# A change to a kernel

A Trainium2 kernel in Tile. Each change is traced through the code before it is run; then its result is given, and at the end why.

## The inputs

From the reference program:

~~~python
D_MODEL = 1024
BATCH = 1
SEQ = 256
DEPTH = 2
CTX_LEN = 256
GRID_W = 64
EPS = 1e-6
N_BRANCH = 4
BRANCH_W = 512
Q_BLOCK = 128
ROPE_BASE = 10000.0
MLA_HEADS = 8
MLA_NOPE = 64
MLA_ROPE = 32
MLA_V = 64
MLA_Q_RANK = 256
MLA_KV_RANK = 128
NA_HEADS = 8
NA_HEAD_DIM = 64
NA_WIN_R = 8
NA_WIN_C = 16
HY_WIDTH = 512
HY_ORDER = 2
HY_SHORT = 3
HY_EMB = 33
HY_FFN = 64
HY_TARGET = 1e-2
HY_FAST_DECAY_PCT = 0.3
HY_SLOW_DECAY_PCT = 1.5
GLA_HEADS = 4
GLA_DK = 64
GLA_DV = 128
GLA_GATE_RANK = 16
GLA_TAU = 16.0
GLA_CHUNK = 64
IN_TOTAL = (MLA_Q_RANK + MLA_KV_RANK + MLA_ROPE + MLA_HEADS * MLA_V
            + 4 * NA_HEADS * NA_HEAD_DIM + (HY_ORDER + 2) * HY_WIDTH
            + 2 * GLA_HEADS * GLA_DK + 2 * GLA_HEADS * GLA_DV + 2 * GLA_GATE_RANK
            + N_BRANCH * D_MODEL)
Z_NAMES = ('mla_z', 'na_z', 'hy_z', 'gla_z')
kernel_name = 'hybrid_parallel_mla_na_hyena_gla'
~~~

The reference program's inputs, by name, type and shape:

~~~text
x: float32 [1, 256, 1024]
c: float32 [1, 1024]
ctx: float32 [1, 256, 1024]
c_ctx: float32 [1024]
ada_w: float32 [2, 1024, 3072]
ada_b: float32 [2, 3072]
pre_g: float32 [2, 1024]
post_g: float32 [2, 1024]
w_in: float32 [2, 1024, 10688]
mla_q_norm: float32 [2, 256]
mla_w_uq: float32 [2, 256, 768]
mla_kv_norm: float32 [2, 128]
mla_w_ukv: float32 [2, 128, 1024]
na_rpb: float32 [2, 8, 15, 31]
hy_conv_w: float32 [2, 3, 1536]
hy_conv_b: float32 [2, 1536]
hy_pe_w1: float32 [2, 33, 64]
hy_pe_b1: float32 [2, 64]
hy_pe_freq: float32 [2, 2, 64]
hy_pe_w2: float32 [2, 64, 64]
hy_pe_b2: float32 [2, 64]
hy_pe_w3: float32 [2, 64, 2048]
hy_skip: float32 [2, 2, 512]
gla_wg2: float32 [2, 2, 16, 256]
gla_bg: float32 [2, 2, 256]
gla_norm: float32 [2, 128]
w_branch: float32 [2, 4, 512, 1024]
w_out: float32 [2, 1024, 1024]
~~~

## The kernel

This version passes the check below. Parts that the changes do not touch are left out, as marked.

~~~python
import math
from contextlib import ExitStack, nullcontext
import numpy as np
import concourse.bass as bass
import concourse.tile as tile
from concourse import mybir
F32 = mybir.dt.float32
F32R = mybir.dt.float32r
U8 = mybir.dt.uint8
AF = mybir.ActivationFunctionType
ALU = mybir.AluOpType
AX = mybir.AxisListType
P = 128
D = 1024
KT = D // P
# ... lines 16 to 19 left out
GRID_W = 64
EPS = 1e-6
CHUNK = 64
# ... lines 23 to 36 left out
    for name, at in (
        [(z, _start(z)) for z in Z_NAMES]
        + [(f"na_{c}", _start("na_qkv") + 512 * i) for i, c in enumerate("qkv")]
        + [(f"hy_{c}", _start("hy_proj") + 512 * i) for i, c in enumerate(("x1", "x2", "u"))]
        + [("gla_qk", _start("gla_qk")), ("gla_v", _start("gla_v"))]
        + [(f"merge{i}", _start("merge") + 512 * i) for i in range(8)]
# ... lines 43 to 53 left out
PAR = {}
# ... lines 55 to 60 left out
def _constants():
# ... lines 62 to 76 left out
    lo, hi = math.log(1e-2) / 1.5, math.log(1e-2) / 0.3
# ... lines 78 to 90 left out
    sc = 96.0 ** -0.5
# ... lines 92 to 96 left out
    same = a // CHUNK == b // CHUNK
    out["causal"] = np.stack([same & (a <= b), same & (a >= b)], axis=1).astype(f32)
    return out
def _pieces(w, k, n):
    b, rows, cols = w.shape
    return w.reshape(b, rows // (k * P), k, P, cols // n, n).transpose(0, 4, 1, 3, 2, 5).reshape(b, -1)
def _layout(x, c, ctx, c_ctx, ada_w, ada_b, pre_g, post_g, w_in, mla_q_norm, mla_w_uq, mla_kv_norm, mla_w_ukv, na_rpb,
            hy_conv_w, hy_conv_b, hy_pe_w1, hy_pe_b1, hy_pe_freq, hy_pe_w2, hy_pe_b2, hy_pe_w3, hy_skip, gla_wg2, gla_bg,
            gla_norm, w_branch, w_out):
    L = DEPTH
# ... lines 107 to 128 left out
    put("sel", np.stack([(np.arange(P) % 32 == v)[None].repeat(L, 0) for v in range(2)], axis=2))
    put("q_norm", mla_q_norm.reshape(L, 2, P).transpose(0, 2, 1))
    put("kv_norm", mla_kv_norm.reshape(L, 1, P).transpose(0, 2, 1))
# ... lines 132 to 137 left out
    put("b2", np.concatenate([hy_pe_b2, hy_pe_b2], axis=1)[:, :, None])
    put("f2", np.concatenate([hy_pe_freq[:, 1]] * 2, axis=1)[:, :, None])
    d["par"] = par
    perm = np.concatenate([np.arange(8, 16), np.arange(0, 8), np.arange(24, 32), np.arange(16, 24)])
# ... lines 142 to 145 left out
    d["w_uq"] = mla_w_uq[:, :, np.concatenate(qcols)].reshape(L, 2, P, 1024).transpose(0, 2, 1, 3)
    kv = np.arange(1024).reshape(8, 128)
    d["w_ukv"] = mla_w_ukv[:, :, np.concatenate([kv[:, :64].ravel(), kv[:, 64:].ravel()])]
# ... lines 149 to 152 left out
    bias = np.full((L, 8, 4, GRID_W, 4, GRID_W), f32(-1e30))
    for r in range(4):
        for rr in range(4):
            bias[:, :, r, :, rr, :] = np.where(inside, na_rpb[:, :, rr - r + 7][:, :, dcol], f32(-1e30))
    d["na_bias"] = bias.reshape(L, 8, 2, P, 256).transpose(0, 1, 3, 2, 4)
    d["w1"] = hy_pe_w1
    d["w2"] = np.concatenate([hy_pe_w2, hy_pe_w2], axis=2)
    d["w3"] = np.concatenate([hy_pe_w3, hy_pe_w3], axis=1)
    d["skip"] = hy_skip
# ... lines 162 to 168 stand in the diff
PI_C2 = float(np.float32(TWO_PI - PI_C1))
PI_C3 = float(np.float32(TWO_PI - PI_C1 - PI_C2))
PI_MAX = 3.1415925
MAGIC = 12582912.0
ADA_AT = (6.0, 8.0, 6.0, 11.0, 15.0, 17.0, 17.5, 19.5)
WAIT = {
    "ada_sum": (1.34, 0.38),
# ... lines 176 to 179 left out
    "norm_ab": (0.16, 0.79),
    "norm_step": (1.25, 0.61),
    "filt_in": (3.1, 4.0),
    "filt_sin1": (6.0, 15.54),
    "filt_sin2": (6.0, 4.8),
    "filt_w3": (4.0, 3.22),
    "filt_step": (0.5, 0.59),
    "filt_sum": (10.0, 11.8),
    "filt_norm": (7.2, 15.6),
# ... lines 189 to 194 stand in the diff
    "latents": (10.5, 12.0),
    "latents_out": (4.21, 0.7),
    "mla_keys": (1.6, 1.78),
    "mla_v": (0.32, 0.22),
    "mla_k": (0.8, 0.5),
    "mla_q": (0.25, 0.5),
    "mla_q_out": (1.7, 1.69),
# ... lines 202 to 218 left out
    "gla_keys": (6.0, 6.0),
    "gla_kT": (0.9, 1.07),
    "gla_at": (0.5, 0.5),
    "gla_scores": (6.1, 4.0),
    "gla_o": (2.0, 0.57),
    "merged": (4.6, 3.55),
    "merged_step": (0.48, 0.0),
# ... lines 226 to 232 stand in the diff
class Block:
    def __init__(self, ctx, tc, dram, out):
        self.tc, self.nc, self.d, self.out = tc, tc.nc, dram, out
        pool = lambda name, bufs, **kw: ctx.enter_context(tc.tile_pool(name=name, bufs=bufs, **kw))
        self.const = pool("const", 1)
        self.small = pool("small", 1)
        self.hp = pool("hp", 1)
        self.mg = pool("mg", 4)
        self.raw = pool("raw", 3)
        self.wp = pool("wp", 8)
# ... lines 243 to 245 left out
        self.tp = pool("tp", 15)
# ... lines 247 to 249 left out
        self.pa = pool("pa", 4, space=bass.MemoryType.PSUM)
        self.pt = pool("pt", 2, space=bass.MemoryType.PSUM)
# ... lines 252 to 256 left out
    def spawn(self, gen, prio):
        t = Task(gen, prio, self.clock)
        i = len(self.tasks)
        while i and self.tasks[i - 1].prio > prio:
            i -= 1
        self.tasks.insert(i, t)
        return t
    def drive(self):
        while self.tasks:
            go, soon = None, None
            for t in self.tasks:
# ... lines 268 to 271 left out
                if t.ready <= self.clock:
                    go = t
                    break
                soon = t.ready if soon is None else min(soon, t.ready)
            if go is None:
                assert soon is not None, "tasks wait for one another"
# ... lines 278 to 288 left out
    def wait(self, name):
        return WAIT[name][self.l]
    def name(self, base):
        self.n += 1
        return f"{base}_{self.n}"
    def S(self, base="s", shape=(P, 512)):
        return self.s.tile(list(shape), F32, tag="s", name=self.name(base))
    def T(self, base="t", shape=(P, 512)):
        return self.tp.tile(list(shape), F32, tag="t", name=self.name(base))
# ... lines 298 to 302 left out
    def pair(self, pool, base):
        tag = "s" if pool is self.s else "t"
        return [pool.tile([P, 512], F32R, tag=tag, name=self.name(base)) for _ in range(2)]
    def G(self, base, shape=(P, 512)):
        return self.gt.tile(list(shape), F32, tag="gt", name=self.name(base))
    def t(self, cols, base="tiny"):
        return self.tiny.tile([P, cols], F32, tag=f"t{cols}", name=self.name(base))
    def ps(self, pool, base, shape=(P, 512)):
        return pool.tile(list(shape), F32, tag="ps", name=self.name(base))
    def mul(self, eng, out, a, b):
        eng.tensor_tensor(out=out, in0=a, in1=b, op=ALU.mult)
    def add(self, eng, out, a, b):
        eng.tensor_tensor(out=out, in0=a, in1=b, op=ALU.add)
    def sub(self, eng, out, a, b):
        eng.tensor_tensor(out=out, in0=a, in1=b, op=ALU.subtract)
    def stt(self, out, a, s, b, op0, op1):
        self.nc.vector.scalar_tensor_tensor(out=out, in0=a, scalar=s, in1=b, op0=op0, op1=op1)
    def ts(self, out, a, s1, op0, s2=None, op1=None, eng=None):
        kw = {} if op1 is None else {"op1": op1}
        (eng or self.nc.vector).tensor_scalar(out=out, in0=a, scalar1=s1, scalar2=s2, op0=op0, **kw)
    def mm(self, out, lhsT, rhs, start=True, stop=True, skip=False, cost=None):
        self.nc.tensor.matmul(out, lhsT, rhs, start=start, stop=stop, skip_group_check=skip)
        if cost is None:
            cols = 1
            for w in rhs.shape[1:]:
                cols *= w
            cost = cols / 2400 if rhs.dtype == F32R else 4 * max(cols, 64) / 2400
        self.clock += cost
    def mm3(self, out, l, r, start, stop):
        self.mm(out, l[0], r[0], start, False, skip=True)
        self.mm(out, l[0], r[1], False, False, skip=True)
        self.mm(out, l[1], r[0], False, stop, skip=True)
# ... lines 335 to 340 stand in the diff
        nc.gpsimd.tensor_scalar(out=m, in0=ss, scalar1=scale, scalar2=EPS, op0=ALU.mult, op1=ALU.add)
        nc.gpsimd.tensor_tensor(out=r, in0=m, in1=self.mhalf[:, :cols], op=ALU.pow)
        return r
    def split(self, hi, lo, src, lo_eng=None):
        self.nc.scalar.copy(hi, src)
        self.sub(lo_eng or self.nc.vector, lo, src, hi.bitcast(F32))
    def piece(self, src, k, n, spare=False):
        nc = self.nc
        raw = self.raw.tile([P, 1024], F32, tag="raw", name=self.name("raw"))
        nc.sync.dma_start(raw[:, : k * n], src.rearrange("(p f) -> p f", p=P))
        out = []
        m = k * n // 2
        for f in range(2):
            if spare:
                hi, lo = (t[:, :m] for t in self.pair(self.s, "w"))
            else:
                hi, lo = (self.wp.tile([P, 512], F32R, tag=tag, name=self.name(tag))[:, :m] for tag in ("wh", "wl"))
            sl = slice(f * m, (f + 1) * m)
            nc.scalar.copy(hi, raw[:, sl])
            self.sub(nc.vector, lo, raw[:, sl], hi.bitcast(F32))
            out += [[t[:, i * n : i * n + n] for t in (hi, lo)] for i in range(k // 2)]
# ... lines 362 to 365 left out
    def w_tok(self, l, name):
        return self.rows([self.w_in(l, name, i, 2, 512) for i in range(4)])
# ... lines 368 to 371 left out
    def rows(halves):
# ... lines 373 to 384 left out
        ps = self.ps(self.pmm, base)
# ... lines 386 to 391 left out
        ps = self.ps(self.pmm, "pc")
# ... lines 393 to 400 left out
    def setup(self):
        nc, d = self.nc, self.d
        C = self.const
        cc = C.tile([P, KT, 2], F32, tag="cc", name="cc")
        nc.scalar.dma_start(cc, d["cc"])
        self.par = []
        self.mhalf = C.tile([P, 4], F32, tag="mhalf", name="mhalf")
# ... lines 408 to 413 left out
        nc.scalar.activation(th, cc, AF.Tanh, scale=0.5)
# ... lines 415 to 419 left out
    def load_first(self):
        nc, d = self.nc, self.d
        C = self.const
# ... lines 423 to 429 left out
    def setup_rest(self):
        nc, d = self.nc, self.d
        C = self.const
        self.kr_tab = C.tile([P, 2, 2, 32], F32, tag="kr_tab", name="kr_tab")
        nc.sync.dma_start(self.kr_tab, d["kr_tab"])
        self.causal = C.tile([P, 2, P], U8, tag="causal", name="causal")
# ... lines 436 to 443 left out
    def pp(self, l, name, i=0, rows=P):
        o, _ = PAR[name]
        return self.par[l][:rows, o + i : o + i + 1]
    def ada_load(self, l, part, j, half, tiles):
        src = self.d["ada_w"][l, part, j, half].rearrange("p k n -> p (k n)")
# ... lines 449 to 452 left out
    def ada_raw(self):
        return [self.raw.tile([P, 1024], F32, tag="raw", name=self.name("adaw"))]
# ... lines 455 to 457 left out
    def ada_sum(self, l, part, j, rows):
        nc = self.nc
        o, _ = PAR["sel"]
        sel = self.par[l][:, o : o + 2]
        ps = self.ps(self.pt, "adat")
# ... lines 463 to 471 left out
        dst = self.ab[l][:, :, part, 2 * j : 2 * j + 2]
# ... lines 473 to 477 left out
        return self.small.tile([P, 256], F32, tag=f"rows{i}", name=self.name("rows"))
    def ada_first(self, pieces):
        for j in range(4):
            yield 0
            for part in range(2):
# ... lines 483 to 486 left out
                rows = self.ada_rows(part)
# ... lines 488 to 491 left out
    def ada_rest(self):
        for l, part in ((0, 2), (1, 0), (1, 1), (1, 2)):
            for j in range(4):
                rows = self.ada_rows(j % 2)
                for half in range(2):
                    w = self.ada_load(l, part, j, half, self.ada_raw())
                    yield self.wait("ada_load")
                    ps = self.ps(self.pa, "ada")
                    self.ada_mm(half, w, ps, True, True)
                    if half:
                        self.add(self.nc.vector, rows, rows, ps[:, 0:256])
                    else:
                        self.nc.vector.tensor_copy(rows, ps[:, 0:256])
                    yield self.wait("ada_gap")
                self.ada_sum(l, part, j, rows)
            if l == 1 and part == 1:
                self.abq[1] = 4
    def gates(self, l, streams):
        nc, d = self.nc, self.d
        out = {s: [] for s in streams}
        for half in range(2):
            sl = slice(half * 512, half * 512 + 512)
            pg = self.T("pg")
            nc.gpsimd.dma_start(pg, d["post_g"][l : l + 1, sl].to_broadcast([P, 512]))
            for s in streams:
                g = self.S("gate")
                nc.gpsimd.dma_start(g, self.gate[l][1 - s : 2 - s, sl].to_broadcast([P, 512]))
                self.mul(nc.gpsimd, g, g, pg)
                out[s].append(g)
        return out
    def norm_in(self, l, s, xt):
        nc = self.nc
        yield self.wait("norm_first" if l == 0 else "norm")
        v = 1 - s
# ... lines 526 to 545 stand in the diff
            for kk in range(2):
# ... lines 547 to 552 stand in the diff
                if kk:
                    nc.scalar.activation(h32[:, kk, :], ps[:, kk, :], AF.Identity, scale=a, bias=b)
                else:
                    self.ts(h32[:, kk, :], ps[:, kk, :], a, ALU.mult, b, ALU.add)
            self.split(*self.hT(s, 2 * q, 0, 256, 2), h32, nc.vector if q % 2 else nc.gpsimd)
            self.hq[s] = q + 1
            yield self.wait("norm_step")
    def sin_of(self, ps, l, bn, fn):
# ... lines 561 to 563 left out
        self.ts(arg, ps, self.pp(l, bn), ALU.add, self.pp(l, fn), ALU.mult)
        self.ts(k, arg, 1.0 / TWO_PI, ALU.mult, MAGIC, ALU.add)
        self.ts(k, k, MAGIC, ALU.subtract)
        self.stt(r, k, -PI_C1, arg, ALU.mult, ALU.add)
        self.stt(arg, k, -PI_C2, r, ALU.mult, ALU.add)
        self.stt(r, k, -PI_C3, arg, ALU.mult, ALU.add)
        self.ts(r, r, PI_MAX, ALU.min, -PI_MAX, ALU.max)
# ... lines 571 to 580 left out
    def filter_in(self, l, n):
# ... lines 582 to 587 left out
        skip = (self.T if l else self.S)("skip")
# ... lines 589 to 596 left out
    def filters(self, l, loaded=None):
# ... lines 598 to 600 left out
        ps = self.ps(self.pa, "f1")
# ... lines 602 to 605 left out
        ps = self.ps(self.pa, "f2")
# ... lines 607 to 613 left out
        for n in range(2):
            f, ab = {}, {}
            win = win or self.window(self.T)
            skip, w3s = more[n] if more else self.filter_in(l, n)
            parts = []
            for dr in range(2):
                w3 = w3s[dr]
                hi, lo = self.F("w3h", F32R, "gh"), self.F("w3l", F32R, "gl")
# ... lines 622 to 645 left out
            sm = {}
# ... lines 647 to 651 left out
            for im in range(2):
                r = []
                for e in range(2):
                    ps = self.ps(self.pa, "hd")
                    self.mm(ps, self.dft[:, 2 * e + im, :], sm[e] if im == 0 else f[0, e])
                    t = self.F("hd")
                    self.mul(nc.vector, t, ps, rn)
                    r.append(t)
                    yield self.wait("filt_dft")
                if im == 0:
                    self.add(nc.gpsimd, r[0], r[0], skip)
                a = self.F("ha")
                self.add(nc.gpsimd, a, r[0], r[1])
                self.sub(nc.vector, r[0], r[0], r[1])
# ... lines 666 to 668 left out
    def zgate(self, l, name, outs, merge_tiles=False):
        nc = self.nc
        g = []
        lo = outs[0] * 256
        for ct in range(4):
            ps = yield from self.proj_chan(l, name, ct, outs)
            if merge_tiles:
                if ct % 2 == 0:
                    pair = self.M("zg")
                z = pair[:, ct % 2, :]
            else:
                z = self.S("zg")
            nc.scalar.activation(z[:, lo:], ps[:, lo:], AF.Tanh, scale=0.5)
            self.stt(z[:, lo:], z[:, lo:], 1.0, ps[:, lo:], ALU.add, ALU.mult)
            g.append(z)
# ... lines 684 to 728 stand in the diff
    def values(self, units, pts, v, ys, g, ct, s):
        yield lambda: all(u.done for u in units) and g() and self.filt_task.done
        py = self.ps(self.pa, "y")
        nb = 2 * len(pts[0])
        for b in range(nb):
            for h in range(2):
                self.mm(py[64 * h : 64 * h + 64, 0:256], v(b, ct * P + 64 * h, ct * P + 64 * h + 64), pts[h][b // 2][:, b % 2, :],
                        b == 0, b == nb - 1, cost=0.22)
        sl = slice(s * 256, s * 256 + 256)
        self.gated(ys, ct, py[:, 0:256], g()[ct][:, sl], sl)
        yield self.wait("values_out")
    def gated(self, ys, ct, src, g, sl):
        nc = self.nc
        y = self.T("y32")
        self.mul(nc.vector, y[:, sl], src, g)
        self.split(ys[0][ct][:, sl], ys[1][ct][:, sl], y[:, sl], nc.gpsimd)
    def latent_in(self, l, ws, streams, outs, lats):
        ps = {2 * s + i: self.ps(self.pa if s == 1 - l else self.pmm, "pa") for s in streams for i in range(2)}
        for tt, q in [(tt, q) for q in (0, 1) for tt in ps] + [(tt, q) for tt in ps for q in (2, 3)]:
# ... lines 748 to 751 left out
            for a, b in ((0, 448),) if l == 0 else ((0, 224), (224, 448)) if tt // 2 in outs else ((256, 448),):
                for kt in (2 * q, 2 * q + 1):
                    w = [t[:, a % n : a % n + b - a] for t in ws(a // n)(kt)]
                    self.mm3(ps[tt][:, a:b], self.hT(tt // 2, kt, tt % 2 * P, tt % 2 * P + P), w, kt == 0 and a != 224, kt == KT - 1)
            if q == 3:
                lats.append(self.spawn(self.latents(l, ps[tt], tt, tt // 2 in outs), 0))
    def latents(self, l, ps, tt, full):
        nc = self.nc
        s = tt // 2
        xt, kr, junk = self.T("xt"), self.T("kr"), self.T("junk")
        ss = self.t(2, "lss")
        if full:
            nc.scalar.activation(junk[:, 0:256], ps[:, 0:256], AF.Square, scale=1.0 / 16, accum_out=ss[:, 0:1])
# ... lines 765 to 772 stand in the diff
        if s == 1:
            v4 = lambda a: a.rearrange("p (h s e) -> p h s e", h=2, s=2)
            self.mul(nc.gpsimd, kr[:, 64:96], kr[:, 0:32], self.kr_tab[:, tt - 2, 0, :])
            self.mul(nc.gpsimd, v4(kr[:, 96:128]), v4(kr[:, 0:32])[:, :, ::-1, :], v4(self.kr_tab[:, tt - 2, 1, :]))
            self.add(nc.gpsimd, kr[:, 0:32], kr[:, 64:96], kr[:, 96:128])
# ... lines 778 to 794 stand in the diff
        lo = outs[0] * 256
        raw = self.ada_raw()[0]
        nc.sync.dma_start(raw, d["w_ukv"][l])
        wk = [self.pair(self.s, "wukv") for _ in range(2)]
        for i in (1, 0):
            self.split(*wk[i], raw[:, i * 512 : i * 512 + 512])
        tab = self.S("qtab", (P, 2, 256))
        nc.gpsimd.dma_start(tab, d["q_tab"])
        ks = [self.pair(self.s, "k") for _ in range(2)]
        for h, rows in ((0, slice(64, 128)), (1, slice(0, 64))):
            kh, kl = (t[rows, :] for t in ks[h])
            self.split(kh, kl, self.rotT[rows, :], nc.gpsimd)
        yield self.wait("mla_keys")
        v = []
        for tt in range(4):
            if tt % 2 == 0:
                pair = self.M("mlav")
            v.append(pair[:, tt % 2, :])
            ps = self.ps(self.pa, "mv")
            self.mm3(ps, [t[:, tt * P : tt * P + P] for t in self.ckvT], wk[1], True, True)
            nc.scalar.copy(v[tt], ps)
            yield self.wait("mla_v")
        def load_q(ct):
            raw = self.ada_raw()[0][:, 0:512]
            nc.sync.dma_start(raw.rearrange("p (b n) -> p b n", b=2), d["w_uq"][l, :, :, ct * 256 : ct * 256 + 256])
            return raw
        wq_next = load_q(0)
        for ct in range(4):
            wq = self.pair(self.tp, "wuq")
# ... lines 824 to 833 left out
            for h in range(2):
# ... lines 835 to 837 left out
                hi, lw = self.pair(self.tp, "q")
                q = self.T("q")
                if lo == 0:
                    sc = self.q_ctx[:, h : h + 1]
# ... lines 842 to 853 left out
        for tt in range(4):
# ... lines 855 to 858 left out
    def na_qk(self, l, outs, qs, ks):
        nc = self.nc
        lo = outs[0] * 256
        for ct in range(4):
            yield lambda: self.na_ct >= ct - 2
            for streams, dst, scale in ((outs, qs, 0.125), ((0, 1), ks, 1.0)):
                ps = yield from self.proj_chan(l, "na_q" if dst is qs else "na_k", ct, streams)
                a = streams[0] * 256
                hi, lw = self.pair(self.s, "qk")
# ... lines 868 to 870 left out
    def na(self, l, outs, qs, ks, v, g, ys):
        nc, d = self.nc, self.d
        for ct in range(4):
            self.na_ct = ct
            bias = []
# ... lines 876 to 883 left out
    def short_conv(self, l, which, ps, ct, outs, keep=False):
        nc = self.nc
        lo = outs[0] * 256
# ... lines 887 to 914 left out
    def hyena_gate(self, l, outs, g):
        lo = outs[0] * 256
# ... lines 917 to 923 left out
    def hyena(self, l, outs, u, x1, g2, ys):
        nc = self.nc
        for n in range(2):
            H = []
# ... lines 928 to 931 left out
            for s in outs:
                ua, ub = [], []
                for im in range(2):
                    po = self.ps(self.pa, "uo")
# ... lines 936 to 947 left out
                for k, uu in enumerate((ua, ub)):
                    e1, e2 = (nc.vector, nc.gpsimd) if k == 0 else (nc.vector, nc.vector)
                    hr, hi = H[2 * k], H[2 * k + 1]
# ... lines 951 to 973 left out
                else:
                    sl = slice(s * 256, s * 256 + 256)
                    for ct in range(4):
                        ps = self.ps(self.pt, "yc")
                        for e in range(2):
                            for im in range(2):
                                self.mm(ps[:, e * P : e * P + P], pq[e][im][:, ct * P : ct * P + P], self.dft[:, 4 + 2 * e + im, :],
# ... lines 981 to 983 left out
                        self.mul(nc.vector, tv(y[:, sl]), ps[:, 0:256].rearrange("p (e j) -> p e j", e=2), tv(g2[ct][:, sl]))
                        self.split(ys[0][ct][:, sl], ys[1][ct][:, sl], y[:, sl], nc.gpsimd)
# ... lines 986 to 988 left out
    def gla_in(self, l, outs):
        nc = self.nc
        lo = outs[0] * 256
        q, k = [], []
        for ct in range(4):
            ps = yield from self.proj_chan(l, "gla_qk", ct, outs if ct < 2 else (0, 1))
            t = self.S("gqk")
            if ct < 2:
                nc.scalar.activation(t[:, lo:], ps[:, lo:], AF.Copy, scale=0.125)
                q.append(t)
            else:
                nc.scalar.copy(t, ps)
                k.append(t)
        v = yield from self.tok_values(l, "gla_v")
        return q, k, v
    def gla(self, l, outs, qkv, g, ys):
# ... lines 1005 to 1018 stand in the diff
                self.ts(mx, ps, bg, ALU.add, 0.0, ALU.max)
                self.sub(nc.vector, mx, mn, mx)
                la[p, r], es[p, r] = mn, mx
                yield self.wait("gla_logit")
        last = None
        for f, bias in ((AF.Exp, 0.0), (AF.Ln, 1.0)):
            for e in es.values():
                with self.tc.issue_after(last) if last is not None else nullcontext():
                    i = nc.scalar.activation(e, e, f, bias=bias)
                last = i.ins if hasattr(i, "ins") else i
# ... lines 1029 to 1056 stand in the diff
            yield self.wait("gla_turn")
        yield self.wait("gla_out")
    def gla_dir(self, p, r, outs, la, q, k, v, o):
        nc = self.nc
        lo = outs[0] * 256
        flip = (lambda a: a) if r == 0 else (lambda a: a[:, ::-1])
        order = list(range(8)) if r == 0 else [3, 2, 1, 0, 7, 6, 5, 4]
        mid, last = (31, 63) if r == 0 else (32, 0)
        b = self.T("gb")
        nc.vector.tensor_tensor_scan(out=flip(b), data0=self.scan_mask, data1=flip(la), initial=0.0, op0=ALU.mult, op1=ALU.add)
        bv = b.rearrange("p (c t) -> p c t", t=CHUNK)
# ... lines 1068 to 1070 left out
        self.sub(nc.gpsimd, fe, bl, bm)
        if r == 0:
            self.add(nc.gpsimd, fe[:, 0:7], fe[:, 0:7], bm[:, 1:8])
        else:
            self.add(nc.gpsimd, fe[:, 1:8], fe[:, 1:8], bm[:, 0:7])
            self.add(nc.gpsimd, fe[:, 0:1], fe[:, 0:1], bm[:, 7:8])
        f = self.t(8, "ff")
        nc.scalar.activation(f, fe, AF.Exp, scale=1.0 / 16)
        self.sub(nc.vector, bv, bv, bm.unsqueeze(2).to_broadcast([P, 8, CHUNK]))
        eq, kt_ = b, self.T("ktl")
# ... lines 1081 to 1091 stand in the diff
            self.tr(ps[:, tt, :], kt_[:, tt * P : tt * P + P])
        kT = self.T("kT", (P, 4, P))
        nc.scalar.copy(kT, ps)
        yield self.wait("gla_kT")
        kv = [self.ps(self.pt, "kv0"), self.ps(self.pt, "kv1")]
        for par in range(2):
            for c in order[:-1]:
                if c % 2 != par:
                    continue
                rows = slice(64 * par, 64 * par + 64)
                for h in range(2):
                    self.mm(kv[par][64 * h : 64 * h + 64, (c // 2) * P : (c // 2) * P + P], kT[rows, c // 2, h * 64 : h * 64 + 64],
                            v(c // 2, (2 * p + h) * P, (2 * p + h) * P + P)[rows], cost=0.11)
        st = {}
        u = None
        sbufs = [self.T("st", (P, 4, P)) if n // 4 in [i // 4 for i, c in enumerate(order) if i and c // 4 in outs] else None for n in (0, 4)]
        ut = self.T("ut", (P, 4, P))
        for n, c in enumerate(order[:-1]):
            src = kv[c % 2][:, (c // 2) * P : (c // 2) * P + P]
            un = ut[:, n % 4, :]
            if u is None:
                nc.vector.tensor_copy(un, src)
            else:
                self.stt(un, u, f[:, order[n - 1] : order[n - 1] + 1], src, ALU.mult, ALU.add)
            u = un
            nxt = order[n + 1]
            if nxt // 4 in outs:
# ... lines 1119 to 1160 stand in the diff
        for s in outs:
            for t in range(2):
                ps = yield from self.tok(w, self.hT, KT, s, t, "pj")
                gates[s, t] = self.G("gt")
                self.nc.scalar.activation(gates[s, t], ps, AF.Tanh, scale=0.5)
        return gates
    def branch_w(self, l, i, c):
        return self.rows([self.piece(self.d["w_branch"][l, i, c, j], 2, 512) for j in range(2)])
    def merge_one(self, w, s, t, c, g, ys, merged, first, eng=None):
        lhs = lambda s, kt, a, b: [y[kt][:, s * 256 + a : s * 256 + b] for y in ys]
        ps = yield from self.tok(w, lhs, 4, s, t, "br")
        dst = merged[s, c][:, t, :]
        if first:
            self.stt(dst, g, 1.0, ps, ALU.add, ALU.mult)
        else:
            self.stt(g, g, 1.0, ps, ALU.add, ALU.mult)
            self.add(eng or self.nc.gpsimd, dst, dst, g)
    def turn_merged(self, s, half, merged, mT):
# ... lines 1179 to 1183 left out
        hi, lo = mT[s]
        for i in range(2):
            ps = self.ps(self.pt, "mt", (P, 4, P))
            for kk in range(4):
                self.tr(ps[:, kk, :], merged[s, half][:, i, kk * P : kk * P + P])
            hv, lv = hi[:, 4 * half : 4 * half + 4, i * P : i * P + P], lo[:, 4 * half : 4 * half + 4, i * P : i * P + P]
            nc.scalar.activation(hv, ps, AF.Copy, scale=0.25)
            self.stt(lv, ps, 0.25, hv.bitcast(F32), ALU.mult, ALU.subtract)
            yield self.wait("merged_step")
        yield self.wait("merged_out")
    def project_out(self, l, streams, mT, turns, gate):
        nc, d = self.nc, self.d
        ws = {half: self.rows([self.piece(d["w_out"][l, half, j], 2, 512, half == 1) for j in range(4)]) for half in (1, 0)}
        for s in streams:
            o = {}
            for i in range(2):
                tt = 2 * s + i
                ss = self.t(2, "pss")
                x = [self.T("x") for _ in range(2)]
                for half in range(2):
                    nc.gpsimd.dma_start(x[half], (d["xin"] if l == 0 else self.xres)[tt][:, half * 512 : half * 512 + 512])
                if i == 0:
                    ps = {half: self.ps(self.pmm, "wo") for half in (1, 0)}
                for step in (0, 1) if i == 0 else ((0, 1),):
                    for half in (1, 0):
                        if i:
                            ps[half] = self.ps(self.pmm, "wo")
                        for k in (step,) if i == 0 else step:
                            yield lambda: turns[s, k].done
                            for kt in range(4 * k, 4 * k + 4):
                                self.mm3(ps[half], [t[:, kt, i * P : i * P + P] for t in mT[s]], ws[half](kt), kt == 0, kt == KT - 1)
                                yield 0
                        if i == 0 and step == 0:
                            continue
# ... lines 1218 to 1228 stand in the diff
                    self.stt(y, y, r, x[half], ALU.mult, ALU.add)
                    if l == DEPTH - 1:
                        nc.sync.dma_start(self.out[i][:, sl], y)
                    elif s == 1:
                        nc.gpsimd.dma_start(self.xres[tt][:, sl], y)
            if l < DEPTH - 1:
                self.spawn(self.norm_in(l + 1, s, [o[0], o[1]]), 0)
    def layer(self, l, ws):
        nc, d = self.nc, self.d
        self.l = l
        outs = (0, 1) if l < DEPTH - 1 else (1,)
# ... lines 1240 to 1246 stand in the diff
            ws = lambda c: w
        else:
            halves = {c: self.rows(self.w_latent(l, (2 * c, 2 * c + 1))) for c in (1, 0)}
            ws = halves.get
        for g in ((0, 1),) if l == 0 else ((1,), (0,)):
            a = self.spawn(self.latent_in(l, ws, g, outs, lats), 0)
            if g[0] in outs:
                yield lambda: a.done
        gz = {}
        ys = self.ytiles()
        def start_mla():
            yield lambda: len(lats) == 4 and all(t.done for t in lats)
            yield from self.mla(l, outs, lambda: gz.get("mla"), ys)
        mla = self.spawn(start_mla(), 1)
        gz["mla"] = yield from self.zgate(l, "mla_z", outs, True)
        qkv = yield from self.gla_in(l, outs)
        if l == 0:
            self.rest = self.spawn(self.ada_rest(), 2)
        gates = yield from self.gate_list(l, 0, (0,), outs)
        yield lambda: mla.done
        for s in outs:
            for half in range(2):
                merged[s, half] = self.M("merged")
        box = {}
        yield from self.merge_list(l, 0, (0,), gates, ys, merged, True)
        gla = self.spawn(self.gla(l, outs, qkv, lambda: gz.get("gla"), box), 1)
# ... lines 1273 to 1298 left out
        self.units, self.pvs = [], []
# ... lines 1300 to 1327 left out
    def main(self):
        nc, d = self.nc, self.d
        self.setup()
        self.h, self.ht, self.hq, self.abq, self.aq = {}, {}, [0, 0], [0, 0], 0
# ... lines 1332 to 1338 left out
        early = lambda half: [self.wp.tile([P, 512], F32, tag=("wh", "wl")[half], name=self.name("adaw")) for _ in range(2)]
        xt = {}
# ... lines 1341 to 1380 left out
~~~

## The check

Each version is built for the chip and then run in the instruction-level simulator with its race detector on. The run must end, and the outputs must be finite and agree with the reference within bounds. A version can fail by a data race, a semaphore race, a deadlock, NaN or inf, wrong values, a read of memory that it has not written, or a refusal by the build. The simulator fills memory that was never written with NaN and refuses most reads of bytes that still belong to an earlier tile. Tile gives a tile its slot at its first write; tiles of one tag take their slots in the order in which the code first writes them, while other ready work may be reordered; a deadlock over slots is found when the kernel is built.

## Change 1, to the kernel above

~~~diff
--- before.py
+++ after.py
@@ -162,7 +162,7 @@
     wg = np.zeros((L, 32, 2, 2, P), f32)
     for r in range(2):
         wg[:, 16 * r : 16 * r + 16, r] = gla_wg2[:, r].reshape(L, 16, 2, P)
-    d["wg2"] = wg
+    d["wg2"] = np.concatenate([wg] * 3, axis=1)
     return {k: np.ascontiguousarray(v) for k, v in d.items()}
 TWO_PI = 2.0 * math.pi
 PI_C1 = 6.28125
@@ -189,6 +189,7 @@
     "filt_dft": (0.1, 0.5),
     "filt_out": (1.82, 4.9),
     "probs": (5.63, 6.4),
+    "probs2": (7.2, 7.6),
     "probs_out": (1.36, 1.13),
     "values_out": (1.14, 5.3),
     "latent_in": (1.5, 1.5),
@@ -226,7 +227,6 @@
     "merged_out": (1.6, 1.44),
     "norm_first": (2.15, 8.0),
 }
-UNITS = (3, 3)
 class Task:
     def __init__(self, gen, prio, ready):
         self.gen, self.prio, self.ready, self.cond, self.done = gen, prio, ready, None, False
@@ -335,6 +335,11 @@
     def tr(self, out, in_):
         self.nc.tensor.transpose(out, in_, self.ident)
         self.clock += 0.107
+    def rstd_of(self, halves):
+        m, r = self.t(1, "ms"), self.t(1, "rstd")
+        self.ts(m, halves[:, 0:1], halves[:, 1:2], ALU.add, EPS, ALU.add)
+        self.nc.gpsimd.tensor_tensor(out=r, in0=m, in1=self.mhalf[:, :1], op=ALU.pow)
+        return r
     def rstd(self, ss, cols, scale=1.0):
         nc = self.nc
         m, r = self.t(cols, "ms"), self.t(cols, "rstd")
@@ -526,20 +531,18 @@
         ab = self.ab[l]
         xn = []
         for i in range(2):
-            ss = self.t(1, "ss")
             a = [self.T("xn"), self.T("xn")]
             ss2 = self.t(2, "ss2")
             for j in range(2):
-                nc.scalar.activation(a[j], xt[j][:, i, :], AF.Square, accum_out=ss2[:, j : j + 1])
-            self.add(nc.vector, ss, ss2[:, 0:1], ss2[:, 1:2])
-            r = self.rstd(ss, 1, 1.0 / D)
+                nc.scalar.activation(a[j], xt[j][:, i, :], AF.Square, scale=D ** -0.5, accum_out=ss2[:, j : j + 1])
+            r = self.rstd_of(ss2)
             for j in range(2):
                 self.ts(a[j], xt[j][:, i, :], r, ALU.mult)
             xn.append(a)
         self.h_alloc(l, s)
         yield self.wait("norm_turn")
         for q in range(4):
-            if self.abq[l] <= q:
+            if s == 0 and self.abq[l] <= q:
                 yield lambda: self.abq[l] > q
                 yield self.wait("norm_ab")
             ps = self.ps(self.pt, "ht", (P, 2, 256))
@@ -547,6 +550,9 @@
                 kt = 2 * q + kk
                 for i in range(2):
                     self.tr(ps[:, kk, i * P : i * P + P], xn[i][kt // 4][:, (kt % 4) * P : (kt % 4) * P + P])
+            if self.abq[l] <= q:
+                yield lambda: self.abq[l] > q
+                yield self.wait("norm_ab")
             h32 = self.T("h32", (P, 2, 256))
             for kk in range(2):
                 a, b = (ab[:, v, i, 2 * q + kk : 2 * q + kk + 1] for i in (1, 0))
@@ -684,45 +690,52 @@
         return g
     def ytiles(self):
         return ([self.F("gh", F32R, "gh") for _ in range(4)], [self.F("gl", F32R, "gl") for _ in range(4)])
-    def unit(self, q, k, nk, bias, pt):
-        nc = self.nc
-        ps = self.ps(self.pa, "sc")
-        self.mm3(ps[:, :nk], q, k, True, True)
-        if bias is not None:
-            self.add(nc.vector, ps[:, 256:512], ps[:, 256:512], bias)
-        mx, sm, rs = self.t(1, "mx"), self.t(1, "sm"), self.t(1, "rs")
-        nc.vector.tensor_reduce(out=mx, in_=ps[:, :nk], axis=AX.X, op=ALU.max, negate=True)
-        p = self.T("p")
-        nc.scalar.activation(p[:, :nk], ps[:, :nk], AF.Exp, bias=mx, scale=1.0, accum_out=sm)
-        nc.vector.reciprocal(rs, sm)
-        self.ts(p[:, :nk], p[:, :nk], rs, ALU.mult)
-        yield self.wait("probs")
+    def unit(self, qk, nk, bias, pts):
+        nc = self.nc
+        nh = len(qk)
+        ps = [self.ps(self.pa, "sc") for _ in qk]
+        for i, (a, b) in enumerate(((0, 0), (0, 1), (1, 0))):
+            for h, (q, k) in enumerate(qk):
+                self.mm(ps[h][:, :nk], q[a], k[b], i == 0, i == 2, skip=True, cost=nk / 2400 / nh)
+        ps_, p = [], []
+        for h in range(nh):
+            if bias is not None:
+                self.add(nc.vector, ps[h][:, 256:512], ps[h][:, 256:512], bias[h])
+            mx, sm, rs = self.t(1, "mx"), self.t(1, "sm"), self.t(1, "rs")
+            nc.vector.tensor_reduce(out=mx, in_=ps[h][:, :nk], axis=AX.X, op=ALU.max, negate=True)
+            p.append(self.T("p"))
+            nc.scalar.activation(p[h][:, :nk], ps[h][:, :nk], AF.Exp, bias=mx, scale=1.0, accum_out=sm)
+            ps_.append((sm, rs))
+        for h, (sm, rs) in enumerate(ps_):
+            nc.vector.reciprocal(rs, sm)
+            self.ts(p[h][:, :nk], p[h][:, :nk], rs, ALU.mult)
+        yield self.wait("probs" if nh == 1 else "probs2")
         nb = nk // P
-        pp = self.ps(self.pt, "pt", (P, 4, P))
-        for b in range(nb):
-            self.tr(pp[:, b, :], p[:, b * P : b * P + P])
-        for b in range(0, nb, 2):
-            if b:
-                nc.vector.tensor_copy(pt[b // 2], pp[:, b : b + 2, :])
-            else:
-                nc.scalar.copy(pt[b // 2], pp[:, b : b + 2, :])
+        for h in range(nh):
+            pp = self.ps(self.pt, "pt", (P, 4, P))
+            for b in range(nb):
+                self.tr(pp[:, b, :], p[h][:, b * P : b * P + P])
+            for b in range(0, nb, 2):
+                if b:
+                    nc.vector.tensor_copy(pts[h][b // 2], pp[:, b : b + 2, :])
+                else:
+                    nc.scalar.copy(pts[h][b // 2], pp[:, b : b + 2, :])
         yield self.wait("probs_out")
     def attention(self, outs, qk, v, bias, ys, g, ct):
+        groups, most = (((0,), (1,)), 3) if bias is None else (((0, 1),), 2)
         last = None
         for s in outs:
             nk = 256 if s == 0 else 512
-            units, pts = [], []
-            for h in range(2):
-                pt = [self.T("pt", (P, 2, 256)) for _ in range(nk // 256)]
-                for i in range(2):
-                    yield lambda: sum(not u.done for u in self.units) < UNITS[self.l]
-                    q, k = qk(h, s * 256 + i * P, nk)
-                    u = self.spawn(self.unit(q, k, nk, bias[h][:, i, :] if s == 1 and bias is not None else None,
-                                             [t[:, :, i * P : i * P + P] for t in pt]), 0)
-                    self.units = [w for w in self.units if not w.done] + [u]
-                    units.append(u)
-                    yield 0
-                pts.append(pt)
+            units = []
+            pts = [[self.T("pt", (P, 2, 256)) for _ in range(nk // 256)] for h in range(2)]
+            for hs, i in ((hs, i) for hs in groups for i in range(2)):
+                yield lambda: sum(not u.done for u in self.units) < most
+                u = self.spawn(self.unit([qk(h, s * 256 + i * P, nk) for h in hs], nk,
+                                         [bias[h][:, i, :] for h in hs] if s == 1 and bias is not None else None,
+                                         [[t[:, :, i * P : i * P + P] for t in pts[h]] for h in hs]), 0)
+                self.units = [w for w in self.units if not w.done] + [u]
+                units.append(u)
+                yield 0
             last = self.spawn(self.values(units, pts, v, ys, g, ct, s), 0)
             self.pvs.append(last)
         return last
@@ -765,8 +778,12 @@
         else:
             nc.gpsimd.memset(ss[:, 0:1], 1.0)
         nc.scalar.activation(junk[:, 256:384], ps[:, 256:384], AF.Square, scale=128 ** -0.5, accum_out=ss[:, 1:2])
-        r = self.rstd(ss, 2)
-        nc.vector.tensor_copy(kr[:, 0:64], ps[:, 384:448])
+        r = self.t(2, "rstd")
+        m = self.t(2, "ms")
+        self.ts(m, ss, EPS, ALU.add)
+        nc.gpsimd.tensor_tensor(out=r, in0=m, in1=self.mhalf[:, :2], op=ALU.pow)
+        nc.vector.tensor_copy(kr[:, 0:32], ps[:, 384:416])
+        nc.vector.tensor_copy(kr[:, 128:224].rearrange("p (r e) -> p r e", r=3), ps[:, 416:448].unsqueeze(1).to_broadcast([P, 3, 32]))
         if full:
             self.ts(xt[:, 0:256], ps[:, 0:256], r[:, 0:1], ALU.mult)
         self.ts(xt[:, 256:384], ps[:, 256:384], r[:, 1:2], ALU.mult)
@@ -778,17 +795,20 @@
         nc.gpsimd.tensor_copy(xt[:, 384:512].rearrange("p (r e) -> p r e", r=4), kr[:, 0:32].unsqueeze(1).to_broadcast([P, 4, 32]))
         yield self.wait("latents")
         sl = slice(tt * P, tt * P + P)
-        pp = self.ps(self.pt, "lat", (P, 4, P))
+        pp = self.ps(self.pa, "lat", (P, 4, P))
         for b in range(0 if full else 2, 4):
             self.tr(pp[:, b, :], xt[:, b * P : b * P + P])
-        for b, dst, g in [(b, self.cqT[b], self.pp(l, "q_norm", b)) for b in range(2) if full] + [(2, self.ckvT, self.pp(l, "kv_norm"))]:
-            hi, lo = (t[:, sl] for t in dst)
-            nc.scalar.activation(hi, pp[:, b, :], AF.Copy, scale=g)
-            self.stt(lo, pp[:, b, :], g, hi.bitcast(F32), ALU.mult, ALU.subtract)
+        parts = [(b, self.cqT[b], self.pp(l, "q_norm", b)) for b in range(2) if full] + [(2, self.ckvT, self.pp(l, "kv_norm"))]
+        for b, dst, g in parts:
+            nc.scalar.activation(dst[0][:, sl], pp[:, b, :], AF.Copy, scale=g)
         nc.scalar.copy(self.rotT[:, sl], pp[:, 3, :])
+        for b, dst, g in parts:
+            self.stt(dst[1][:, sl], pp[:, b, :], g, dst[0][:, sl].bitcast(F32), ALU.mult, ALU.subtract)
         pg = self.ps(self.pt, "glrp")
-        self.tr(pg[:32, 0:P], kr[:, 32:64])
-        nc.scalar.copy(self.glrT[:32, sl], pg[:32, 0:P])
+        self.tr(pg[:96, 0:P], kr[:, 128:224])
+        g = self.glrT[:96, sl]
+        nc.scalar.copy(g, pg[:96, 0:P])
+        self.sub(nc.vector, g[64:96], pg[64:96, 0:P], g[64:96].bitcast(F32))
         yield self.wait("latents_out")
     def mla(self, l, outs, g, ys):
         nc, d = self.nc, self.d
@@ -1005,14 +1025,17 @@
         nc, d = self.nc, self.d
         q, k, v = qkv
         lo = outs[0] * 256
-        wg = self.T("wg2", (P, 2, 2, P))
-        nc.gpsimd.dma_start(wg[:32], d["wg2"][l])
+        raw = self.T("wg2", (P, 2, 2, P))
+        nc.gpsimd.dma_start(raw[:96], d["wg2"][l])
+        wg = self.tp.tile([P, 2, 2, P], F32R, tag="t", name=self.name("wg"))
+        nc.scalar.copy(wg[:96], raw[:96])
+        self.sub(nc.vector, wg[32:64], raw[32:64], wg[32:64].bitcast(F32))
         yield self.wait("gla_in")
         la, es = {}, {}
         for p in range(2):
             for r in range(2):
                 ps = self.ps(self.pa, "lg")
-                self.mm(ps, wg[:32, r, p, :], self.glrT[:32, :])
+                self.mm(ps, wg[:96, r, p, :], self.glrT[:96, :])
                 mn, mx = self.S("mn"), self.T("ee")
                 bg = self.pp(l, "bg", 2 * r + p)
                 self.ts(mn, ps, bg, ALU.add, 0.0, ALU.min)
@@ -1029,28 +1052,30 @@
         for key, e in es.items():
             self.sub(nc.gpsimd, la[key], la[key], e)
         yield self.wait("gla_decay")
-        o = {tt: self.S("glao") for tt in range(2 * outs[0], 4)}
+        o = [self.S("glao", (P, 4, P)) for _ in range(4)]
         for p in range(2):
             ts_ = []
             for r in range(2):
                 ts_.append(self.spawn(self.gla_dir(p, r, outs, la[p, r], q[p], k[p], v, o), 0))
                 yield self.wait("gla_dir")
             yield lambda: all(t.done for t in ts_)
-        ss = {}
-        for tt in o:
-            sq, ss[tt] = self.T("osq"), self.t(4, "oss")
-            nc.scalar.activation(sq, o[tt], AF.Square)
-            nc.vector.tensor_reduce(out=ss[tt], in_=sq.rearrange("p (h e) -> p h e", h=4), axis=AX.X, op=ALU.add)
-        for tt in o:
-            rs = self.rstd(ss[tt], 4, 1.0 / P)
-            ov = o[tt].rearrange("p (h e) -> p h e", h=4)
-            self.mul(nc.vector, ov, ov, rs.unsqueeze(2).to_broadcast([P, 4, P]))
+        t0 = 2 * outs[0]
+        nt = 4 - t0
+        ss = []
+        for h in range(4):
+            sq = self.T("osq", (P, 4, P))
+            ss.append(self.t(4, "oss"))
+            nc.scalar.activation(sq[:, t0:], o[h][:, t0:], AF.Square)
+            nc.vector.tensor_reduce(out=ss[h][:, :nt], in_=sq[:, t0:], axis=AX.X, op=ALU.add)
+        for h in range(4):
+            rs = self.rstd(ss[h][:, :nt], nt, 1.0 / P)
+            self.mul(nc.vector, o[h][:, t0:], o[h][:, t0:], rs.unsqueeze(2).to_broadcast([P, nt, P]))
         yield self.wait("gla_norm")
         yield lambda: g() is not None
         for h in range(4):
             ps = self.ps(self.pt, "ot")
-            for tt in o:
-                self.tr(ps[:, tt * P : tt * P + P], o[tt][:, h * P : h * P + P])
+            for tt in range(t0, 4):
+                self.tr(ps[:, tt * P : tt * P + P], o[h][:, tt, :])
             y = self.T("y32")
             self.stt(y[:, lo:], ps[:, lo:], self.pp(l, "gla_norm"), g()[h][:, lo:], ALU.mult, ALU.mult)
             self.split(ys[0][h][:, lo:], ys[1][h][:, lo:], y[:, lo:], nc.gpsimd)
@@ -1081,11 +1106,8 @@
         nc.scalar.activation(kt_, b, AF.Exp, scale=-1.0 / 16)
         self.mul(nc.vector, kt_, kt_, k)
         nc.scalar.activation(eq[:, lo:], b[:, lo:], AF.Exp, scale=1.0 / 16)
-        qp = [self.T("qp"), self.T("qp")]
-        for h in range(2):
-            z, w = slice(64 * (1 - h), 64 * (1 - h) + 64), slice(64 * h, 64 * h + 64)
-            nc.gpsimd.memset(qp[h][z, lo:], 0.0)
-            self.mul(nc.vector, qp[h][w, lo:], q[w, lo:], eq[w, lo:])
+        qt = self.T("qp")
+        self.mul(nc.vector, qt[:, lo:], q[:, lo:], eq[:, lo:])
         yield self.wait("gla_keys")
         ps = self.ps(self.pt, "ktp", (P, 4, P))
         for tt in range(4):
@@ -1119,42 +1141,45 @@
                 s_ = sbufs[(n + 1) // 4][:, (n + 1) % 4, :]
                 self.ts(s_, u, f[:, c : c + 1], ALU.mult, eng=nc.gpsimd)
                 st[nxt] = s_
-        ats = {}
-        for s in outs:
-            at = ats[s] = self.T("at", (P, 2, 2, P))
-            nc.gpsimd.memset(at, 0.0)
-            ps = self.ps(self.pa, "atp", (P, 2, 2, P))
-            for i in range(2):
-                tt = 2 * s + i
+        tts = [2 * s + i for s in outs for i in range(2)]
+        t0 = tts[0]
+        ps = [self.ps(self.pa, "atp", (P, 4, CHUNK)) for _ in range(2)]
+        at = [self.T("at", (P, 4, P)) for _ in range(2)]
+        for h in range(2):
+            nc.gpsimd.memset(at[h][:, t0:], 0.0)
+        for tt in tts:
+            for h in range(2):
+                rows = slice(64 * h, 64 * h + 64)
+                for cc in range(2):
+                    t = slice(tt * P + 64 * cc, tt * P + 64 * cc + 64)
+                    self.mm(ps[h][64 * cc : 64 * cc + 64, tt, :], kt_[rows, t], qt[rows, t], cost=0.035)
+        for h in range(2):
+            for cc in range(2):
+                rows = slice(64 * cc, 64 * cc + 64)
+                nc.vector.copy_predicated(at[h][rows, t0:, 64 * cc : 64 * cc + 64],
+                                          self.causal[rows, r, 64 * cc : 64 * cc + 64].unsqueeze(1).to_broadcast([64, len(tts), 64]),
+                                          ps[h][rows, t0:, :])
+        yield self.wait("gla_at")
+        yield self.wait("gla_scores")
+        po = [self.ps(self.pa, "go", (P, 4, P)) for _ in range(2)]
+        for tt in tts:
+            for h in range(2):
+                self.mm(po[h][:, tt, :], at[h][:, tt, :], v(tt, (2 * p + h) * P, (2 * p + h) * P + P), tt == t0, False, skip=True)
+        for tt in tts:
+            for cc in range(2):
+                c = 2 * tt + cc
+                if c not in st:
+                    continue
                 for h in range(2):
-                    self.mm(ps[:, i, h, :], kt_[:, tt * P : tt * P + P], qp[h][:, tt * P : tt * P + P])
-            nc.vector.copy_predicated(at.rearrange("p i h t -> p (i h) t"), self.causal[:, r, :].unsqueeze(1).to_broadcast([P, 4, P]),
-                                      ps.rearrange("p i h t -> p (i h) t"))
-            yield self.wait("gla_at")
-        yield self.wait("gla_scores")
-        for s in outs:
-            at = ats[s]
-            po = self.ps(self.pa, "go", (P, 2, 2, P))
-            for i in range(2):
-                tt = 2 * s + i
-                for h in range(2):
-                    self.mm(po[:, i, h, :], at[:, i, h, :], v(tt, (2 * p + h) * P, (2 * p + h) * P + P), i == 0 and h == 0, False, skip=True)
-            for i in range(2):
-                tt = 2 * s + i
-                for cc in range(2):
-                    c = 2 * tt + cc
-                    if c not in st:
-                        continue
-                    for h in range(2):
-                        self.mm(po[64 * cc : 64 * cc + 64, i, h, :], qp[h][:, c * CHUNK : c * CHUNK + CHUNK], st[c], False, True, skip=True)
-            for i in range(2):
-                dst = o[2 * s + i][:, 2 * p * P : 2 * p * P + 2 * P]
-                src = po[:, i].rearrange("p h t -> p (h t)")
-                if r == 0:
-                    nc.scalar.copy(dst, src)
-                else:
-                    self.add(nc.vector, dst, dst, src)
-            yield self.wait("gla_o")
+                    rows = slice(64 * h, 64 * h + 64)
+                    self.mm(po[h][64 * cc : 64 * cc + 64, tt, :], qt[rows, c * CHUNK : c * CHUNK + CHUNK], st[c][rows], False, True, skip=True, cost=0.06)
+        for h in range(2):
+            dst, src = o[2 * p + h][:, t0:], po[h][:, t0:]
+            if r == 0:
+                nc.scalar.copy(dst, src)
+            else:
+                self.add(nc.vector, dst, dst, src)
+        yield self.wait("gla_o")
     def merge_gates(self, l, i, c, outs):
         w = self.w_tok(l, f"merge{2 * i + c}")
         gates = {}
@@ -1218,11 +1243,9 @@
                         if i == 0:
                             o[half] = self.M("o")
                         junk = self.T("junk")
-                        nc.scalar.activation(junk, ps[half], AF.Square, accum_out=ss[:, half : half + 1])
+                        nc.scalar.activation(junk, ps[half], AF.Square, scale=D ** -0.5, accum_out=ss[:, half : half + 1])
                         self.mul(nc.vector, o[half][:, i, :], ps[half], gate[s][half])
-                s1 = self.t(1, "ss")
-                self.add(nc.vector, s1, ss[:, 0:1], ss[:, 1:2])
-                r = self.rstd(s1, 1, 1.0 / D)
+                r = self.rstd_of(ss)
                 for half in (1, 0):
                     sl = slice(half * 512, half * 512 + 512)
                     y = o[half][:, i, :]
@@ -1240,7 +1263,7 @@
         merged = {}
         self.units, self.pvs = [], []
         self.cqT = [self.pair(self.s, "cqT"), self.pair(self.s, "cqT")]
-        self.ckvT, self.rotT, self.glrT = self.pair(self.s, "ckvT"), self.S("rotT"), self.S("glrT")
+        self.ckvT, self.rotT, self.glrT = self.pair(self.s, "ckvT"), self.S("rotT"), self.s.tile([P, 512], F32R, tag="s", name=self.name("glrT"))
         lats = []
         if l == 0:
             w = self.rows(ws)
~~~

### Trace

**Step 1. Inventory, in diff order.**
- `d["wg2"]` gets axis 1 three times (32 → 96 rows).
- `WAIT` gains `"probs2"`; `UNITS` goes.
- `rstd_of` is new: tag `t1`, VectorE then GpSimd.
- `norm_in`: scaled Square; a `pt` tile may now be held over a yield.
- `unit`/`attention`: one or two heads per unit; tags `ps` (pa, pt), `t`, `t1`.
- `latents`: VectorE add of EPS, three copies in `kr[:, 128:224]`, `lat` moves from `pt` to `pa`, `glrT` rows 0:96.
- `gla`: `wg` as F32R with 96 rows; `o` indexed by head; norm per head.
- `gla_dir`: one `qt` for two `qp`; scores per 64-chunk; `po` per head.
- `project_out`: scaled Square and `rstd_of`.
- `glrT` becomes F32R.

**Step 2. rstd_of.** `scale=D ** -0.5` is 1/32, so each accumulator holds sum(x²)/1024. `halves[:, 0:1] + halves[:, 1:2] + EPS` equals the old mean plus EPS. In `norm_in`, j = 0, 1 write both columns. In `project_out` i = 0, step 0 hits `continue`, and step 1 writes halves 1 and 0; i = 1 writes both. A [P,1] pointer scalar beside an immediate is legal on VectorE. In `latents` the old scale was 1.0, so `ss + EPS` agrees, and `ss[:, 0:1]` is memset when not full.

**Step 3. Does norm_in's held tile starve `pt`?** For s = 1 the transposes now fill `ht` before `yield lambda: self.abq[l] > q`. The producer needs `ps = self.ps(self.pt, "adat")`. `pt` has two slots. For s = 0 the first condition waits before allocation, and the second is then already true, so only the s = 1 task holds a slot. `adat` takes the other and can cycle there, since slots come from a free pool. `kv0` and `kv1` need both slots, but layer 0's `gla` precedes `project_out`, which spawns the next norm, and layer 1's gla follows its norm. For l = 0 no gla runs yet. No cycle shows.

**Step 4. Unit with one head.** For `bias is None`, groups are (0,), (1,) and i = 0, 1: the order h0i0, h0i1, h1i0, h1i1 as before, limit 3. The pairs (0,0), (0,1), (1,0) repeat `mm3`, start on the first, stop on the last. The `pt` tiles are made earlier, but their slots come at first write, in the same order.

**Step 5. Unit with two heads.** i = 0 and 1, each with two `sc` banks, limit 2. Matmuls alternate ps[0], ps[1]; each head has its own bank, so different row tiles never meet in one. A start clears only its own bank. Each bank is fully read (bias add, max, Exp) before the generator yields, so four `pa` slots are not held across yields. For s = 0 `bias` is None; for s = 1 `bias[h]` indexes the new list. `t1` first writes run mx0, sm0, mx1, sm1, rs0, rs1, all with readers in the same step. `p` tiles in flight rise from 3 to 4. In layer 0, with 4 `pt` from the old s = 1, 2 from the new s = 0 and 4 `p`, that is 10 of 15, the bias tiles not counted; in layer 1, where old and new ct each bring 4 `pt`, it is 12. Background users of tag `t` are partly left out, so some risk remains there.

**Step 6. Second half of the unit.** Each head takes one `pp`; nb = 2 or 4 transposes fill the columns read; `pts[h][b // 2]` gets the 128-column slice. `values` reads `pts[h][b // 2][:, b % 2, :]`, the same [head][block] layout, after all units are done.

**Step 7. lat in `pa`.** `latent_in` holds two `pa` tiles over yields (s = 1 at l = 0, s = 0 at l = 1). `lat` is filled and read within one step. Four slots leave room for it and one filter tile. Columns read: b = 0, 1 only if full, then 2 and 3, all transposed. The `hi` for each part is written before its `stt`.

**Step 8. Gate low-rank split.** `kr[:, 0:32]`, scratch 64:128 and copies 128:224 do not overlap. The copy is [P,3,32] from PSUM 416:448. The transpose gives 96 rows. `scalar.copy(g, ...)` rounds all; the `sub` makes rows 64:96 the remainder, with partition starts 64 throughout and just one PSUM input. On the weight side rows 32:64 become `raw - hi`, also aligned at 32. Sum over K = 96: hi·hi, hi(g)·lo(w), lo(g)·hi(w), which is the same three-term scheme as `mm3`. Both operands are F32R and each writer outputs F32R. Four latents write all 512 columns before MLA starts, and gla follows. The declaration of the DRAM shape is left out.

**Step 9. Chunk scores.** `ps[h]` is (P,4,64), 1 KiB, padded to one bank. At tt = 0, h = 0, cc = 0: keys 0..63 on output rows 0..63, columns for queries 0..63. At cc = 1: rows 64..127, tokens 64..127. At tt = 3, h = 1, cc = 1: `kt_[64:128, 448:512]` into ps[1][64:128, 3]. Row tile h always writes bank h; the cc tiles differ by column tile. Every matmul is its own group, so a cleared bit costs nothing. The mask block `causal[rows, r, 64cc:64cc+64]` is the diagonal block, and the off-diagonal is the memset's zero. That equals the old `same` mask. Mask, data and output start at 64·cc.

**Step 10. Is the accumulation in `po` sound?** For each bank start is set at tt == t0 alone; K = 128 and M = 128 clear all four quadrants, so tt = 1..3 overwrite on clear bits. Next come `qt[rows, chunk]` with `st[c][rows]`, start False, onto set bits: adds. State rows 64h hold head h's keys, since `kv[par][64 * h ...]` wrote them, so cutting to `rows` replaces the old zero padding exactly. c = 0 (r = 0) and c = 3 (r = 1) are absent from `st` and skipped.

Could po[1] see two row tiles at once? Its full K = 128 matmuls use rows 0..127, and the later ones use rows 64..127: a shared row group, and the chip reference in the Trainium skill's TensorE page has matmuls start and finish in program order. The collision measured in the PSUM page is between different row tiles of one tiling mode; h = 0 and h = 1 go to different banks. A full tile beside a half tile in one bank is not covered by that measurement, so a checker's view of it stays slightly open.

**Step 11. Order of copy and add on `o`.** r = 0 copies, r = 1 adds. r = 0 is spawned first, with equal priority and identical waits, so its step k is always issued before r = 1's. o[0], o[1] are written at p = 0; o[2], o[3] at p = 1. Regions `[:, t0:]` are what the square, multiply and transpose read. Reduce output is nt wide and `rs` is nt wide. The final transpose `o[h][:, tt, :]` gives channels by tokens, as before.

**Step 12. Slots.** In gla_dir at outs = (1,): `qp` 2 → 1, `at` 1 → 2, net zero; at l = 0 one fewer. `o` in layer 1 takes 4 rather than 2 `s` slots, the number layer 0 already takes with wider streams. `raw` plus `wg` overlap for one step; `raw` is released by readers already issued.

**Step 13. Weighing.** No printed line gives a fault. The riskiest new access is the half-row accumulation into `po[h]`, closed by `po[h]` being a bank per head with start only at `tt == t0`. Remaining doubts are tag `t` pressure in the two-head unit and the unseen references to `UNITS`. The forecast is that it passes.

Verdict before the run: it passes the check (chance of passing: 75 in 100).

### Result

The version passed the check.

## Why change 1 passed

A near version deadlocked:

~~~text
DeadlockException: Deadlock detected!
Tile adat_105_346 (needed by I-347, InstMatmult from kernel.py::324) is waiting for a slot of tag 'ps' of pool 'pt' (bufs=2); all of that tag's slots are held by ht_103_336, ht_104_341.
Tile wh_28_181 (needed by I-183, InstTensorCopy from kernel.py::364) is waiting for a slot of tag 'wh' of pool 'wp' (bufs=8); all of that tag's slots are held by adaw_10_145, adaw_11_146, adaw_14_153, adaw_15_154, adaw_18_161, adaw_19_162, wh_23_171, wh_25_175.
Tile raw_181_734 (needed by I-735, InstDMACopy from kernel.py::355) is waiting for a slot of tag 'raw' of pool 'raw' (bufs=3); all of that tag's slots are held by raw_27_179, raw_40_205, raw_45_215.
[cut]
~~~

From that version to this one (the hunks that bear on the fault; 4 others are left out):

~~~diff
--- before.py
+++ after.py
@@ -544,4 +543,7 @@
         yield self.wait("norm_turn")
         for q in range(4):
+            if s == 0 and self.abq[l] <= q:
+                yield lambda: self.abq[l] > q
+                yield self.wait("norm_ab")
             ps = self.ps(self.pt, "ht", (P, 2, 256))
             for kk in range(2):
~~~

The weak place is the `pt` pool, with two slots. `norm_in` now transposes into `ht` and may then stop at the second `yield lambda: self.abq[l] > q`, still holding that tile. The event awaited depends on `ada_sum`, which itself takes `self.ps(self.pt, "adat")`.

In the near version both stream tasks could stop there. Its message says so: `adat_105_346` waits for tag `ps` of `pt`, held by `ht_103_336` and `ht_104_341`. Neither `ht` could be read and released before the scale and shift existed, and those needed `adat`. That these two belong to s = 0 and s = 1 is likely, as the message gives no stream. The `wh` and `raw` waits it lists are likely backlog behind this.

This version adds `if s == 0 and self.abq[l] <= q:` with its yield before the `ht` tile is made. Only s = 1 can then hold a slot while waiting, and one remains for `adat`. The four other differing hunks are not printed; they are described as not bearing on the fault. The deciding rule, that a tile without a free slot of its tag waits and a cycle is reported at build, comes from the message and the stated check. The kernel before the change waited before allocating for both streams.

The trace in hindsight. Step 3 decided it: it counted two `pt` slots, one held by s = 1 and one left for `adat`, which rules out the cycle the near version met. Step 13 names the half-row accumulation into `po[h]` as riskiest and leaves out the slot cycle that step 3 had closed. Step 11's "always issued before" rests partly on left-out lines of `drive`, and step 3's statement that the producer needs `adat` rests, for layer 0, on left-out lines of `ada_first`. The pass settles the tag `t` pressure and the unseen uses of `UNITS` for this build. It settles only the checker's view of full and half row tiles in one `po` bank; the chip was not run.

To carry over. When a change lets tasks fill a PSUM tile before waiting for a value, count the tasks that can hold that pool's slots at once, and check that the value's producer still finds a slot in the same pool.
